# A change to a kernel

A Trainium2 kernel in raw Bass for eight cores. Each change is traced through the code before it is run; then its result is given, and at the end why.

## The inputs

From the reference program:

~~~python
D_MODEL = 1024
BATCH = 1
SEQ = 16384
DEPTH = 1
N_MEM = 256
D_MIX = D_MODEL
D_A = D_MIX // 2
D_B = D_MIX - D_A
CONV_A_W = 3
CONV_B_W = 31
D_IN_ALL = 3 * D_A + 2 * D_B
XA_HEADS = 4
XA_HEAD_DIM = D_MODEL // XA_HEADS
D_FF = int(math.ceil((8 * D_MODEL / 3) / 256) * 256)
RMS_EPS = 1e-6
LN_EPS = 1e-5
kernel_name = "hybrid_parallel_conv_groups_xattn_swiglu"
def setup_inputs(seed: int = 0) -> dict:
    key = jax.random.key(seed)
    ks = jax.random.split(key, 24)
    f32 = jnp.float32
    def w(k, shape, fan_in):
        return jax.random.normal(k, shape, f32) * (fan_in ** -0.5)
    def gain(k, n):
        return jnp.ones((n,), f32) + 0.05 * jax.random.normal(k, (n,), f32)
    return {
        "x": jax.random.normal(ks[0], (BATCH, SEQ, D_MODEL), f32),
        "mem": jax.random.normal(ks[1], (BATCH, N_MEM, D_MODEL), f32),
        "mix_pre_g": gain(ks[2], D_MODEL),
        "w_mix_in": w(ks[3], (D_MODEL, D_IN_ALL), D_MODEL),
        "conv_a_w": w(ks[4], (CONV_A_W, D_A), CONV_A_W),
        "conv_b_w": w(ks[5], (CONV_B_W, D_B), CONV_B_W),
        "conv_b_b": 0.02 * jax.random.normal(ks[6], (D_B,), f32),
        "ln_b_g": gain(ks[7], D_B),
        "ln_b_b": 0.02 * jax.random.normal(ks[8], (D_B,), f32),
        "w_mix_out": w(ks[9], (D_MIX, D_MODEL), D_MIX),
        "mix_post_g": gain(ks[10], D_MODEL),
        "xa_pre_g": gain(ks[11], D_MODEL),
        "mem_norm_g": gain(ks[12], D_MODEL),
        "w_q": w(ks[13], (D_MODEL, XA_HEADS * XA_HEAD_DIM), D_MODEL),
        "w_k": w(ks[14], (D_MODEL, XA_HEADS * XA_HEAD_DIM), D_MODEL),
        "w_v": w(ks[15], (D_MODEL, XA_HEADS * XA_HEAD_DIM), D_MODEL),
        "w_o": w(ks[16], (XA_HEADS * XA_HEAD_DIM, D_MODEL), XA_HEADS * XA_HEAD_DIM),
        "xa_post_g": gain(ks[17], D_MODEL),
        "ffn_pre_g": gain(ks[18], D_MODEL),
        "w_gate": w(ks[19], (D_MODEL, D_FF), D_MODEL),
        "w_up": w(ks[20], (D_MODEL, D_FF), D_MODEL),
        "w_down": w(ks[21], (D_FF, D_MODEL), D_FF),
        "ffn_post_g": gain(ks[22], D_MODEL),
    }
~~~

## The kernel

This version passes the check below. Parts that the changes do not touch are left out, as marked.

~~~python
from contextlib import ExitStack
import numpy as np
import concourse.bass as bass
import concourse.mybir as mybir
from concourse.bass_utils import run_bass_kernel_spmd
F32 = mybir.dt.float32
BF16 = mybir.dt.bfloat16
ALU = mybir.AluOpType
AF = mybir.ActivationFunctionType
AX = mybir.AxisListType
NCORES = 8
D = 1024
SEQ = 16384
TPC = SEQ // NCORES
NB = TPC // 128
FT = 512
NF = TPC // FT
HALO = 32
# ... lines 19 to 21 left out
P = 16
TAU = TPC // P
HT = HALO // P
TW = HT + TAU
COLS = P * TW
NQ = 5
QW = COLS // NQ
GC = 128 // P
NG = 512 // GC
# ... lines 31 to 34 left out
SM_LNG = 12
SM_LNB = 16
SM_G2 = 20
# ... lines 38 to 40 left out
SM_N = 52
SB_BASE = 17408
SB_END = 229344
class Waits:
# ... lines 45 to 47 left out
    def wait_ge(self, sem, v):
        if self.passed.get(sem.name, 0) < v:
            self.e.wait_ge(sem, v)
            self.passed[sem.name] = v
def build_program():
    nc = bass.Bass("TRN2", target_bir_lowering=False)
    dr = lambda name, shape, kind="ExternalInput", dt=F32: nc.dram_tensor(name, shape, dt, kind=kind).ap()
# ... lines 55 to 60 left out
    gain_d = dr("gains", [4, 128, D])
# ... lines 62 to 70 left out
    wo_d = dr("w_o", [128, 8, D])
# ... lines 72 to 76 left out
    GN_MIXPOST, GN_XAPOST, GN_FFPRE, GN_FFPOST = range(4)
    MUL, ADD, POW = ALU.mult, ALU.add, ALU.pow
    with ExitStack() as stack:
        def buf(name, shape, dt, off):
            nbytes = int(np.prod(shape[1:])) * (4 if dt == F32 else 2)
            assert SB_BASE + off + nbytes <= SB_END, (name, off)
            return nc.alloc_sbuf_tensor_at(name, list(shape), dt, offset=SB_BASE + off)
# ... lines 84 to 86 left out
        lns = buf("lns", [128, 160], F32, 41472)
        winc = buf("winc", [128, 4, 8, 256], BF16, 45056)
        ya = buf("ya", [128, NB, 4, 128], BF16, 45056)
        wsb = buf("wsb", [128, NG * ND * P], BF16, 204800)
        xTs = [buf("xTs%d" % i, [128, 8, QW], F32, o) for i, o in enumerate((61440, 77824, 91136))]
        zst = buf("zst", [128, NG, P, GC], BF16, 61440)
        yb = buf("yb", [128, NB, 4, 128], BF16, 61440)
        wconv = buf("wconv", [128, NG * ND, 128], BF16, 77824)
        sqs = buf("sq", [128, 8 * QW], F32, 104448)
# ... lines 96 to 105 stand in the diff
        hmT = buf("hmT", [128, 8, NMEM], BF16, 193824)
        ones = buf("ones", [128, 128], F32, 197920)
        zph = buf("zph", [128, NG, HT], BF16, 198432)
        mkb = buf("mkb", [128, GC], BF16, 198688)
        hh = buf("hh", [128, 8, HT, P], BF16, 198720)
# ... lines 111 to 119 stand in the diff
        xs = buf("xs", [128, 4, D], F32, 126976)
        h2T = buf("h2T", [128, 8, 128], BF16, 147456)
        pT = buf("pT", [128, 8, 128], BF16, 149504)
        pb = buf("pb", [128, 2, D], BF16, 151552)
        G3 = buf("G3", [128, D], F32, 155648)
# ... lines 125 to 139 left out
        sm = buf("sm", [128, SM_N], F32, o)
# ... lines 141 to 147 left out
        pp = [stack.enter_context(nc.psum_tensor("pp%d" % i, [128, 1024], F32)) for i in range(4)]
# ... lines 149 to 152 left out
        def sem(name):
            return stack.enter_context(nc.semaphore(name))
        l_xT = [[sem("l_xT%d_%d" % (i, k)) for k in range(5)] for i in range(3)]
        l_wc = [sem("l_wc%d" % c) for c in range(4)]
        l_wg = [sem("l_wg%d" % k) for k in range(4)]
        l_wb = sem("l_wb")
        l_wk, l_wv, l_wq, l_wo, l_wout = sem("l_wk"), sem("l_wv"), sem("l_wq"), sem("l_wo"), sem("l_wout")
        l_gu = [sem("l_gu%d" % j) for j in range(NJ)]
        l_wd = [sem("l_wd%d" % j) for j in range(NJ // 2)]
        l_x = [sem("l_x%d" % s) for s in range(8)]
        s_x = [sem("s_x%d" % s) for s in range(8)]
        l_sm, l_id, l_cb, l_wsm, l_zT, s_zh = (sem(n) for n in ("l_sm", "l_id", "l_cb", "l_wsm", "l_zT", "s_zh"))
        l_g1, l_g2, l_g3, l_g4 = sem("l_g1"), sem("l_g2"), sem("l_g3"), sem("l_g4")
        p_r, p_cv, p_glu, p_h, p_kv, p_b, p_zt, p_conv, p_nt = (sem(n) for n in (
            "p_r", "p_cv", "p_glu", "p_h", "p_kv", "p_b", "p_zt", "p_conv", "p_nt"))
        p_A, p_B, p_out, p_ta, p_sc, p_tp, p_t3, p_gu = (sem(n) for n in (
            "p_A", "p_B", "p_out", "p_ta", "p_sc", "p_tp", "p_t3", "p_gu"))
        a_sq, a_lg, a_r, a_cv, a_glu, a_kv, a_cat, a_zt, a_yb, a_am, a_bm = (sem(n) for n in (
            "a_sq", "a_lg", "a_r", "a_cv", "a_glu", "a_kv", "a_cat", "a_zt", "a_yb", "a_am", "a_bm"))
        a_sqp, a_sqa, a_sq3, a_exp, a_ta, a_t3, a_sg = (sem(n) for n in (
            "a_sqp", "a_sqa", "a_sq3", "a_exp", "a_ta", "a_t3", "a_sg"))
# ... lines 174 to 184 stand in the diff
        CVO += [(q, c) for q in range(2, NQ) for c in range(4)]
# ... lines 186 to 193 stand in the diff
        def ev_slot(n):
            return EVI[n] % 3
        def ev_used(n):
# ... lines 197 to 203 stand in the diff
            if 0 <= s - 3 < NB:
                OUTO.append(NB + s - 3)
            if 0 <= s - 4 < NB:
# ... lines 207 to 216 left out
                DXO.append(s)
            if 0 <= s - 2 < NB:
# ... lines 219 to 226 stand in the diff
        DXO += list(range(2 * NB, 3 * NB))
        for t in range(NF):
# ... lines 229 to 231 left out
        TO += [("f", B) for B in range(4, NB)]
        OUTI, RI, DXI = order(OUTO), order(RS), order(DXO)
        TBANK = {n: i % 2 for i, n in enumerate(TO)}
        PO = [("c",) + u for u in CVO]
        for n in GS:
            if n[0] == "kv":
                PO += [("kv", n[1], 0), ("kv", n[1], 1)]
            elif n[0] == "b":
# ... lines 240 to 250 stand in the diff
                PO.append(("gu", 0, 3))
            if 0 <= s - 3 < NB:
                PO.append(("p", NB + s - 3))
        for t in range(NF):
            PO += [("gu", t, j) for j in range(4 if t == 0 else 0, NJ)] + [("p", 2 * NB + 4 * t + b) for b in range(4)]
        PAIR = {n: 1 + i % 3 for i, n in enumerate(PO)}
        assert len(PAIR) == len(PO)
# ... lines 258 to 263 left out
        HS.update({("f", B): B % 2 for B in range(4, NB)})
        last, HS_BEFORE = {}, {}
        for n in HSO + [("f", B) for B in range(4, NB)]:
# ... lines 267 to 297 left out
            i = (RI[n] - 1) % NST
            return st[:, i, 0:1], st[:, i, 2:3]
# ... lines 300 to 306 stand in the diff
            return [(0, 2), (2, 4), (4, 6), (6, 7), (7, 8)] if t < 3 else [(0, 2), (2, 4), (4, 6), (6, 8)]
        def squares(t, k):
# ... lines 309 to 321 left out
        def pe_program(e):
# ... lines 323 to 344 left out
            def t8(src, n, freed):
                h = tbank(n, freed)
                q.wait_ge(d_c, C_IDENT)
# ... lines 348 to 350 left out
            def R(t):
                h = tbank(("R", t), (a_lg, t + 1))
                q.wait_ge(d_c, C_ONES)
                q.wait_ge(*summed(t, len(pieces(t))))
                mm(pp[0][:, h * 512:h * 512 + qn(t)], ones[:], acc[:, t % 2, 0:qn(t)], 0, 1).then_inc(p_r, 1)
            def cv_unit(t, c):
# ... lines 357 to 360 left out
                for n, kc in [(n, kc) for kc in range(8) for n in range(2)]:
                    q.wait_ge(d_h, 8 * t + kc + 1)
# ... lines 363 to 368 left out
            def glu(b):
# ... lines 370 to 374 left out
                if b is None:
                    q.wait_ge(d_c, C_HH)
                for n in range(2):
# ... lines 378 to 381 left out
                    i.then_inc(p_glu, 1)
                held[p] = ((a_glu, GI[n0]), (d_z, GI[n0]))
            def halo_z():
                p = pair(("hzp",))
                q.wait_ge(l_zT, 16 * HT)
                q.wait_ge(d_c, C_IDENT)
# ... lines 388 to 393 left out
            def kv(v):
                q.wait_ge(l_wv if v else l_wk, 16)
                q.wait_ge(d_h, 8 * NQ + 8)
                for h in range(2):
                    p = pair(("kv", v, h))
                    for e4 in range(4):
# ... lines 400 to 402 left out
                        for kc in range(8):
                            i = mm(pp[p][:, e4 * 256:(e4 + 1) * 256], wkv[:, kc, ec * 128:(ec + 1) * 128], hmT[:, kc, :], kc, 8)
                        i.then_inc(p_kv, 1)
                    held[p] = ((a_kv, 2 * v + h + 1), (a_kv, 2 * v + h + 1))
            def b_unit(c):
                q.wait_ge(l_wb, 16)
                for h in range(2):
                    p = pair(("b", c, h))
                    for n in range(2):
                        free(p, n)
                        s = 8 * h + 4 * n
                        for kc in range(8):
                            i = mm(pp[p][:, n * 512:(n + 1) * 512].rearrange("p (s t) -> p s t", t=TAU), winb[:, c, kc, :],
# ... lines 416 to 421 stand in the diff
                   (a_zt, k + 1)).then_inc(p_zt, 1)
# ... lines 423 to 429 stand in the diff
                        free(p, gg // 4)
                        q.wait_ge(d_wc, g // 4 + 1)
                    for d in range(ND):
                        i = mm(pp[p][:, gg * 128:(gg + 1) * 128], zp[:, g, HT - d:HT - d + TAU],
                               wconv[:, g * ND + d, :], d, ND)
                i.then_inc(p_conv, 1)
                held[p] = ((d_conv, k + 1), (d_conv, k + 1))
# ... lines 437 to 443 stand in the diff
                p = pair(("p", b))
                q.wait_ge(l_wout, 16)
                for n in range(2):
                    free(p, n)
                    for kc in range(8):
                        if kc < 4:
                            q.wait_ge(d_ya, 2 * kc + b // 8 + 1)
                            y = ya[:, b, kc, :]
                        else:
                            q.wait_ge(a_yb, 4 * (b // 4) + kc - 3)
                            y = yb[:, b, kc - 4, :]
                        i = mm(pp[p][:, n * 512:(n + 1) * 512], y, w_out[:, kc, n * 512:(n + 1) * 512], kc, 8)
                i.then_inc(p_out, 1)
                held[p] = ((d_t, DXI[b]), (d_t, DXI[b]))
            def a_mm(dc):
                p = pair(("A", dc))
                q.wait_ge(l_wq, 16)
                q.wait_ge(a_kv, 2)
# ... lines 462 to 467 left out
                i.then_inc(p_A, 1)
                fr = am_done(dc)
                held[p] = (fr, fr)
            def b_mm(rc):
                p = pair(("B", rc))
                q.wait_ge(l_wo, 16)
                q.wait_ge(a_kv, 4)
                for n in range(2):
                    free(p, n)
                    for e2 in range(2):
                        ec = 2 * (rc // 2) + e2
                        i = mm(pp[p][:, n * 512:(n + 1) * 512], VT[:, ec, (rc % 2) * 128:(rc % 2 + 1) * 128],
                               wo[:, ec, n * 512:(n + 1) * 512], e2, 2)
                i.then_inc(p_B, 1)
                fr = (d_bm, rc // 2 + 1) if rc % 2 else (a_bm, rc // 2 + 1)
                held[p] = (fr, fr)
# ... lines 484 to 486 left out
            def t3(B):
                q.wait_ge(d_h3, B + 1)
                t8(lambda kc: hst[HS[("f", B)]][:, kc * 128:(kc + 1) * 128], ("f", B), (a_t3, B + 1)).then_inc(p_t3, 1)
# ... lines 490 to 497 stand in the diff
                        m = mm(pp[p][:, n * 512:(n + 1) * 512], h2T[:, kc, :], Am[:, kc, n * 512:(n + 1) * 512], kc, 8)
                m.then_inc(p_sc, 1)
# ... lines 500 to 503 left out
            def attn(i):
                p = pair(("p", NB + i))
                q.wait_ge(d_pT, i + 1)
                q.wait_ge(a_bm, 4)
                q.wait_ge(d_bm, 4)
                for n in range(2):
                    free(p, n)
                    for kc in range(8):
                        m = mm(pp[p][:, n * 512:(n + 1) * 512], pT[:, kc, :], Bm[:, kc, n * 512:(n + 1) * 512], kc, 8)
# ... lines 513 to 525 left out
            def down(t, b):
                n0 = 2 * NB + 4 * t + b
                p = pair(("p", n0))
                for j in range(NJ):
                    q.wait_ge(d_a, NJ * t + j + 1)
                    q.wait_ge(l_wd[j // 2], 16)
                    for n in range(2):
                        if j == 0:
                            free(p, n)
                        m = mm(pp[p][:, n * 512:(n + 1) * 512], actb[:, acslot(j), b * 128:(b + 1) * 128],
# ... lines 536 to 543 left out
            for n in GS:
                if n[0] == "g":
                    glu(n[1])
                elif n[0] == "hz":
                    glu(None)
                elif n[0] == "hzp":
                    halo_z()
                elif n[0] == "kv":
# ... lines 552 to 586 stand in the diff
                    scores(s - 2)
                if s == 18:
# ... lines 589 to 598 left out
        def act_program(e):
            q = Waits(e)
            squared = [(a_sq, 0)]
            def junk_free(sem, v):
                q.wait_ge(*squared[0])
                squared[0] = (sem, v)
            def square(t, part=None):
                n = qn(t)
                for k, (k0, k1) in enumerate(pieces(t)):
# ... lines 608 to 610 left out
                    if t:
                        q.wait_ge(*summed(t - 1, takes(t - 1, k1 - 1 if t < NQ else 7)))
                    e.activation(out=sqs[:, k0 * n:k1 * n].rearrange("p (k n) -> p k n", n=n), in_=xTs[t % 3][:, k0:k1, 0:n],
                                 func=AF.Square).then_inc(a_sq, 1)
            def rstd_cols(t):
                n = qn(t)
                q.wait_ge(p_r, t + 1)
                q.wait_ge(d_c, C_EPS)
                if t >= 2:
                    q.wait_ge(d_h, 8 * (t - 1))
                e.activation(out=Rb[:, t % 2, 0:n], in_=pp[0][:, (t % 2) * 512:(t % 2) * 512 + n], func=AF.Ln,
                             bias=epsc[:, 1:2]).then_inc(a_lg, 1)
                q.wait_ge(a_lg, t + 1)
                e.activation(out=Rb[:, t % 2, 0:n], in_=Rb[:, t % 2, 0:n], func=AF.Exp, scale=-0.5).then_inc(a_r, 1)
# ... lines 625 to 627 left out
            def cv_ev(t, c):
# ... lines 629 to 631 left out
                e.activation(out=ev[:, ev_slot(n), 0:QW], in_=pp[PAIR[n]][:, 0:QW], func=AF.Copy).then_inc(a_cv, 1)
            def glu_ev(n):
                m = 128 if n[0] == "g" else HALO
                ev_free(n)
                q.wait_ge(p_glu, 2 * GI[n] - 1)
                e.activation(out=ev[0:m, ev_slot(n), :], in_=pp[PAIR[n]][0:m, 0:512], func=AF.Tanh, scale=0.5).then_inc(a_glu, 1)
            def kv_out(v):
                for h in range(2):
                    q.wait_ge(p_kv, 8 * v + 4 * h + 4)
                    q.wait_ge(d_wc, 16 if v else 0)
                    e.activation(out=(VT if v else KT)[:, h * 4:(h + 1) * 4, :], in_=pp[PAIR[("kv", v, h)]][:, :].rearrange(
                        "p (a n) -> p a n", a=4), func=AF.Copy).then_inc(a_kv, 1)
            def tap(c):
                q.wait_ge(o_cv, c + 1)
                if c:
                    q.wait_ge(d_ya, 2 * c)
# ... lines 648 to 655 stand in the diff
                                     "p (r t) -> p r t", t=TAU), func=AF.Silu,
                                 scale=sm[:, SM_LNG + c:SM_LNG + c + 1],
                                 bias=sm[:, SM_LNB + c:SM_LNB + c + 1]).then_inc(a_yb, 1)
            def post_sq(n):
# ... lines 660 to 663 left out
                e.activation(out=sgb[:, :] if n >= 2 * NB else junk[:, :], in_=pp[PAIR[("p", n)]][:, :], func=AF.Square,
                             scale=1.0 / 32.0, accum_out=rst(("p", n))[0]).then_inc(a_sqp, 1)
            def sqa(i):
                q.wait_ge(d_x, DXI[i])
                junk_free(a_sqa, i + 1)
                e.activation(out=junk[:, :], in_=xtile(("r", i)), func=AF.Square, scale=1.0 / 32.0,
                             accum_out=rst(("a", i))[0]).then_inc(a_sqa, 1)
            def sq3(B):
                if B < 4:
                    q.wait_ge(d_x, DXI[NB + B])
                    junk_free(a_sq3, B + 1)
                    e.activation(out=junk[:, :], in_=xtile(("r", B)), func=AF.Square, scale=1.0 / 32.0,
                                 accum_out=rst(("f", B))[0]).then_inc(a_sq3, 1)
                    return
                q.wait_ge(*loaded(("f", B)))
                q.wait_ge(*hs_read(HS_BEFORE[("f", B)]))
                e.activation(out=hst[HS[("f", B)]], in_=xtile(("f", B)), func=AF.Square, scale=1.0 / 32.0,
                             accum_out=rst(("f", B))[0]).then_inc(a_sq3, 1)
            def tac(i):
# ... lines 683 to 685 left out
                e.activation(out=h2T[:, :, :], in_=tbv(TBANK[("a", i)]).rearrange("p (k n) -> p k n", n=128),
                             func=AF.Copy).then_inc(a_ta, 1)
            def t3c(B):
                q.wait_ge(p_t3, B + 1)
# ... lines 690 to 693 left out
                e.activation(out=h3[t % 2][:, :, b * 128:(b + 1) * 128], in_=tbv(TBANK[("f", B)]).rearrange(
                    "p (k n) -> p k n", n=128), func=AF.Copy).then_inc(a_t3, 1)
            def softmax_exp(i):
# ... lines 697 to 700 left out
                for hd in range(4):
                    e.activation(out=pb[:, i % 2, hd * 256:(hd + 1) * 256], in_=pp[PAIR[("s", i)]][:, hd * 256:(hd + 1) * 256],
                                 func=AF.Exp, bias=mx[:, m, hd:hd + 1], accum_out=mx[:, m, 4 + hd:5 + hd]).then_inc(a_exp, 1)
            def silu_gu(t, j):
# ... lines 705 to 710 left out
                e.activation(out=sg[:, j % 2, :], in_=pp[PAIR[("gu", t, j)]][:, 0:512], func=AF.Silu).then_inc(a_sg, 1)
# ... lines 712 to 728 left out
            for t in range(2, NQ):
# ... lines 730 to 733 left out
                if t + 2 <= NQ:
                    square(t + 2, (0, 1))
                cv_ev(t, 3)
                if t + 2 <= NQ:
# ... lines 738 to 740 left out
            for n in GS:
                if n[0] in ("g", "hz"):
# ... lines 743 to 754 stand in the diff
            def am(dc):
# ... lines 756 to 767 stand in the diff
                if 0 <= s - 2 < NB:
                    tac(s - 2)
                if 0 <= s - 5 < 4:
                    t3c(s - 5)
                if s < NB:
# ... lines 773 to 788 stand in the diff
                    silu_gu(0, 3)
            for t in range(NF):
# ... lines 791 to 799 left out
        def dve_program(e):
# ... lines 801 to 821 left out
            def h_cols(t, k0, k1):
# ... lines 823 to 825 left out
                for kc in range(k0, k1):
                    g = (SM_GX if t < NQ else SM_GM) + kc
                    out = hT[:, kc, t * QW:(t + 1) * QW] if t < NQ else hmT[:, kc, :]
                    stt(out, xTs[t % 3][:, kc, 0:n], sm[:, g:g + 1], Rb[:, t % 2, 0:n], MUL, MUL).then_inc(d_h, 1)
            def cv_mul(t, c):
# ... lines 831 to 834 left out
                tt(cvx[:, c, o:o + QW], pp[PAIR[n]][:, 512:512 + QW], ev[:, ev_slot(n), 0:QW], MUL).then_inc(d_cv, 1)
            def glu_z(n):
                q.wait_ge(a_glu, GI[n])
                q.wait_ge(p_glu, 2 * GI[n])
                if n[0] == "g":
                    stt(zst[:, :, n[1], :], ev[:, ev_slot(n), :].rearrange("p (g c) -> p g c", c=GC), 1.0,
                        pp[PAIR[n]][:, 512:1024].rearrange("p (g c) -> p g c", c=GC), ADD, MUL).then_inc(d_z, 1)
                else:
                    stt(zh[:, :], ev[0:HALO, ev_slot(n), :], 1.0, pp[PAIR[n]][0:HALO, 512:1024], ADD, MUL).then_inc(d_z, 1)
            def build_wc(part):
# ... lines 845 to 848 left out
                q.wait_ge(d_c, C_MASK)
                q.wait_ge(p_r, NQ + 1)
                tt(wconv[:, a:a + gd, :].rearrange("p a (r c) -> p (a r) c", r=P),
                   mkb[:, :].unsqueeze(1).broadcast_to([128, R, GC]),
                   wsb[:, a * P:a * P + R].unsqueeze(2).broadcast_to([128, R, GC]), MUL).then_inc(d_wc, 1)
            def conv_a(c, k):
                if k == 1:
                    q.wait_ge(a_cat, c + 1)
                else:
                    q.wait_ge(d_cat, 2 * c + 1)
                ct = cat[:, :].rearrange("p (s t) -> p s t", t=TAU)
                stt(ct, cvx[:, c, :].rearrange("p (s t) -> p s t", t=TW)[:, k:k + P, HT:TW],
                    sm[:, SM_CAW + k * 4 + c:SM_CAW + k * 4 + c + 1], ct, MUL, ADD).then_inc(d_cat, 1)
            def b_mul(c, half=None):
                q.wait_ge(d_cat, 2 * c + 2)
                for h in (0, 1) if half is None else (half,):
                    q.wait_ge(p_b, 2 * c + h + 1)
                    tt(ya[:, 8 * h:8 * h + 8, c, :], pp[PAIR[("b", c, h)]][:, :].rearrange("p (s t) -> p s t", t=TAU),
                       cat[:, h * 1024:(h + 1) * 1024].rearrange("p (s t) -> p s t", t=TAU), MUL).then_inc(d_ya, 1)
            def stats(n):
                q.wait_ge(d_conv, 8)
                for r in range(4 * n, 4 * n + 4):
                    e.bn_stats(out=lns[:, r * 6:r * 6 + 6], in_=zc[:, r, :]).then_inc(d_st, 1)
                for r in range(4 * n, 4 * n + 4):
                    q.wait_ge(d_st, r + 1)
                    e.bn_aggr(out=lns[:, 96 + 2 * r:98 + 2 * r], in_=lns[:, r * 6:r * 6 + 6]).then_inc(d_ag, 1)
            def nbias(n):
                q.wait_ge(o_ln, n + 1)
                mv = lns[:, 96 + 8 * n:104 + 8 * n].rearrange("p (r k) -> p r k", k=2)
                stt(lns[:, 144 + 4 * n:148 + 4 * n], mv[:, :, 0], -1.0, lns[:, 128 + 4 * n:132 + 4 * n], MUL, MUL).then_inc(d_nb, 1)
            def norm(n):
                q.wait_ge(d_nb, n + 1)
                for r in range(4 * n, 4 * n + 4):
                    e.tensor_scalar(out=zc[:, r, :], in0=zc[:, r, :], scalar1=lns[:, 128 + r:129 + r],
                                    scalar2=lns[:, 144 + r:145 + r], op0=MUL, op1=ADD).then_inc(d_ln, 1)
            def post_gain(n, g, lg):
# ... lines 885 to 890 left out
                tt(tm_of(n)[:, :], pp[PAIR[("p", n)]][:, :], g[:, :], MUL).then_inc(d_t, 1)
            def post_add(n, x):
# ... lines 893 to 895 left out
                stt(xtile(x), tm_of(n)[:, :], rst(("p", n))[1], xtile(x), MUL, ADD).then_inc(d_x, 1)
            def ha(i):
# ... lines 898 to 901 left out
                e.tensor_scalar(out=hst[HS[("a", i)]], in0=xtile(("r", i)), scalar1=rst(("a", i))[1], scalar2=None,
                                op0=MUL).then_inc(d_ha, 1)
            def h3x(B):
                q.wait_ge(o_r, RI[("f", B)])
# ... lines 906 to 909 left out
                stt(hst[HS[("f", B)]], xtile(("r", B) if B < 4 else ("f", B)), rst(("f", B))[1], G2[:, :], MUL, MUL).then_inc(d_h3, 1)
# ... lines 911 to 919 left out
            def act_mul(t, j):
# ... lines 921 to 927 left out
                tt(actb[:, acslot(j), :], pp[PAIR[("gu", t, j)]][:, 512:1024], sg[:, j % 2, :], MUL).then_inc(d_a, 1)
            e.memset(ones[:], 1.0 / D).then_inc(d_c, 1)
            e.memset(epsc[:, 0:1], -0.5).then_inc(d_c, 1)
            e.memset(epsc[:, 1:2], RMS_EPS).then_inc(d_c, 1)
# ... lines 932 to 937 left out
            e.tensor_copy(out=ident[:], in_=idf[:]).then_inc(d_c, 1)
# ... lines 939 to 953 left out
            for t in range(2, NQ):
# ... lines 955 to 960 left out
            q.wait_ge(d_h, 8 * NQ)
            e.tensor_copy(out=hh[:, :, :, :], in_=hT[:, :, :].rearrange("p k (s t) -> p k t s", t=TW)[:, :, 0:HT, :]).then_inc(d_c, 1)
            e.tensor_copy(out=mkb[:], in_=sm[:, SM_MASK:SM_MASK + GC]).then_inc(d_c, 1)
# ... lines 964 to 970 stand in the diff
                    glu_z(n)
# ... lines 972 to 977 stand in the diff
                    build_wc(part)
                    part += 1
# ... lines 980 to 994 stand in the diff
                tt(zc[:, :, k * 64:(k + 1) * 64].rearrange("p r (g c) -> p g r c", c=GC),
# ... lines 996 to 1021 stand in the diff
                if 0 <= s - 4 < NB:
                    post_gain(NB + s - 4, G3, l_g3)
# ... lines 1024 to 1026 left out
                elif s < 19:
                    act_mul(0, s - NB)
                if 0 <= s - 3 < NB:
                    q.wait_ge(p_tp, s - 2)
# ... lines 1031 to 1042 stand in the diff
                    q.wait_ge(p_sc, s - 1)
                    e.tensor_reduce(out=mx[:, (s - 2) % 4, 0:4], in_=pp[PAIR[("s", s - 2)]][:, :].rearrange(
# ... lines 1045 to 1050 stand in the diff
                for j in range(NJ):
                    if t or j >= 4:
                        act_mul(t, j)
# ... lines 1054 to 1059 left out
        def pool_program(e):
            q = Waits(e)
            steps = [0]
            def rstd(n):
# ... lines 1064 to 1066 left out
                elif n[0] == "a":
# ... lines 1068 to 1074 left out
                q.wait_ge(d_c, C_POW)
# ... lines 1076 to 1088 left out
            def edge(c):
                q.wait_ge(d_cv, CI[(NQ - 1, c)])
                v = cvx[:, c, :].rearrange("p (s t) -> p s t", t=TW)
                e.tensor_copy(out=v[:, 0:2, HT:TW], in_=v[:, P:P + 2, HT - 1:TW - 1]).then_inc(o_cv, 1)
            def ln_rstd(n):
                mv = lns[:, 96 + 8 * n:104 + 8 * n].rearrange("p (r k) -> p r k", k=2)
                r = lns[:, 128 + 4 * n:132 + 4 * n]
                q.wait_ge(d_ag, 4 * n + 4)
                e.tensor_scalar(out=r, in0=mv[:, :, 1], scalar1=LN_EPS, scalar2=None, op0=ADD).then_inc(o_le, 1)
                q.wait_ge(o_le, n + 1)
                e.tensor_tensor(out=r, in0=r, in1=epsc[:, 0:1].broadcast_to([128, 4]), op=POW).then_inc(o_ln, 1)
# ... lines 1100 to 1118 left out
            add_squares(NQ)
            for c in range(4):
# ... lines 1121 to 1135 stand in the diff
                    rstd(("p", NB + s - 4))
# ... lines 1137 to 1144 stand in the diff
                if s == 16:
                    for m in (5, 6, 7, 8):
                        load_wd(m)
                if s == 18:
                    q.wait_ge(p_sc, NB)
                    for m in (1, 2, 3, 4):
                        load_wd(m)
                if 0 <= s - 4 < 4:
# ... lines 1153 to 1158 stand in the diff
            load_wd(0)
            for m in (9, 10):
                q.wait_ge(*stored(("x2", 12 + m - 9)))
# ... lines 1162 to 1168 left out
        def sp_program(e):
# ... lines 1170 to 1176 left out
            def columns(t):
                n = qn(t)
                for k, (k0, k1) in enumerate(pieces(t)):
                    src = xT_d[t, :, k0:k1, :] if t < NQ else memT_d[:, k0:k1, :]
                    e.dma_start(out=xTs[t % 3][:, k0:k1, 0:n], in_=src).then_inc(l_xT[t % 3][k], 16)
            columns(0)
            e.dma_start(out=sm[:], in_=small_d).then_inc(l_sm, 16)
# ... lines 1184 to 1187 left out
            for t in range(3, NQ + 1):
                q.wait_ge(d_h, 8 * (t - 2))
                columns(t)
            q.wait_ge(d_z, GI[("hz",)])
            for t in range(HT):
                e.dma_start(out=zh_d[t:t + 1, :].rearrange("t (s c) -> (t s) c", c=512), in_=zh[t * P:(t + 1) * P, :]).then_inc(s_zh, 16)
            q.wait_ge(s_zh, 16 * HT)
# ... lines 1195 to 1212 stand in the diff
                store(("x2", i), x2_d[i])
                if i + 8 < NB:
# ... lines 1215 to 1220 left out
            e.dma_start(out=G4[:], in_=gain_d[GN_FFPOST]).then_inc(l_g4, 16)
            for t in range(NF):
                if t + 1 < NF:
                    for b in range(4):
                        B = 4 * t + 4 + b
                        q.wait_ge(*stored(("x2", B)))
                        if t == 0:
                            q.wait_ge(*stored(("x2", 8 + b)))
                        else:
                            q.wait_ge(*stored(("out", B - 8)))
                        load(("f", B), x2_d[B])
                for b in range(4):
                    B = 4 * t + b
                    q.wait_ge(*stored(("x2", B)))
                    if t + 1 < NF:
                        q.wait_ge(d_h3, B + 5)
                    else:
                        q.wait_ge(*stored(("out", B - 4)))
                    load(("o", B), x2_d[B])
                    if b >= 2:
                        q.wait_ge(d_x, DXI[2 * NB + B - 2])
# ... lines 1242 to 1316 left out
~~~

## The check

Each version is built for the chip and then run in the instruction-level simulator with its race detector on. The run must end, and the outputs must be finite and agree with the reference within bounds. A version can fail by a data race, a semaphore race, a deadlock, NaN or inf, wrong values, a read of memory that it has not written, or a refusal by the build. The simulator fills memory that was never written with NaN and refuses most reads of bytes that still belong to an earlier tile. The race detector takes semaphore waits and drains, with what follows from them, as order. Queue order serves between TensorE's matmuls and transposes, except in the row-tile case below; on another engine it does not order a compute instruction's write after an earlier compute instruction's read, whatever the distance. It also counts as data races, when nothing orders them, two engines on one PSUM bank and 32-partition quadrant, reads included; two matmuls from different row tiles of one tiling mode into one bank and quadrant; and two Pool instructions in which different Q7 cores both read or both write the same 16 partitions, the cores being counted from each operand's start partition. A wait on an engine's compute instruction covers its earlier compute instructions. Most reads of SBUF or PSUM bytes last written under another tensor's name are refused, padding included.

## Change 1, to the kernel above

~~~diff
--- before.py
+++ after.py
@@ -96,10 +96,11 @@
         acc = buf("acc", [128, 2, 2 * QW], F32, 117760)
         zT = buf("zT", [HT, NG, P, GC], BF16, 110592)
         wkv = buf("wkv", [128, 8, D], BF16, 126976)
-        zp = buf("zp", [128, NG, TW], BF16, 126976)
-        wo = buf("wo", [128, 8, D], BF16, 126976)
+        zp = buf("zp", [128, NG, TW], BF16, 0)
+        wqT = buf("wqT", [128, 8, D], BF16, 126976)
         wing = buf("wing", [128, 8, D], BF16, 143616)
-        zc = buf("zc", [128, P, 512], BF16, 143616)
+        zc = buf("zc", [128, P, 512], BF16, 16640)
+        wo = buf("wo", [128, 8, D], BF16, 143616)
         cvx = buf("cvx", [128, 4, (2 + P) * TW], BF16, 160000)
         ev = buf("ev", [128, 3, 512], F32, 178720)
         cat = buf("cat", [128, TPC], F32, 184864)
@@ -111,9 +112,8 @@
         zh = buf("zh", [HALO, 512], BF16, 199232)
         KT = buf("KT", [128, 8, NMEM], BF16, 200704)
         idf = buf("idf", [128, 128], F32, 200704)
-        cb = buf("cb_s", [128, 512], F32, 204800)
+        cb = buf("cb_s", [128, 512], F32, 42112)
         VT = buf("VT", [128, 8, NMEM], BF16, 206848)
-        wqT = buf("wqT", [128, 8, D], BF16, 77824)
         Bm = buf("Bm", [128, 8, D], BF16, 77824)
         Am = buf("Am", [128, 8, D], BF16, 94208)
         w_out = buf("w_out_s", [128, 8, D], BF16, 110592)
@@ -174,11 +174,11 @@
         o_ac, o_cv, o_e, o_r, o_le, o_ln = (sem(n) for n in ("o_ac", "o_cv", "o_e", "o_r", "o_le", "o_ln"))
         d_c, d_ac, d_h, d_cv, d_z, d_wc, d_cat, d_ya = (sem(n) for n in (
             "d_c", "d_ac", "d_h", "d_cv", "d_z", "d_wc", "d_cat", "d_ya"))
-        d_conv, d_st, d_ag, d_nb, d_ln, d_am, d_bm = (sem(n) for n in (
-            "d_conv", "d_st", "d_ag", "d_nb", "d_ln", "d_am", "d_bm"))
+        d_conv, d_st, d_ag, d_nb, d_ln, d_am, d_bm, a_ln = (sem(n) for n in (
+            "d_conv", "d_st", "d_ag", "d_nb", "d_ln", "d_am", "d_bm", "a_ln"))
         d_t, d_x, d_ha, d_max, d_rec, d_p, d_pT, d_h3, d_a = (sem(n) for n in (
             "d_t", "d_x", "d_ha", "d_max", "d_rec", "d_p", "d_pT", "d_h3", "d_a"))
-        C_ONES, C_POW, C_EPS, C_IDENT, C_HH, C_MASK, C_G2, C_ZPH, C_ZP0 = range(1, 10)
+        C_ONES, C_POW, C_EPS, C_IDENT, C_HH, C_MASK, C_G2, C_ZPH, C_ZP0, C_ZP1 = range(1, 11)
         def order(names):
             return {n: i + 1 for i, n in enumerate(names)}
         CVO = [(0, 0), (0, 1), (0, 2), (1, 0), (1, 1), (1, 2), (0, 3), (1, 3)]
@@ -186,8 +186,8 @@
         CI = order(CVO)
         RAFTER = {(0, 2): 1, (0, 3): 2, (2, 1): 3, (3, 1): 4, (4, 1): 5}
         GS = [("g", 0), ("g", 1), ("g", 2), ("hz",), ("g", 3), ("g", 4), ("kv", 0), ("g", 5), ("g", 6), ("b", 0),
-              ("g", 7), ("g", 8), ("hzp",), ("g", 9), ("g", 10), ("g", 11), ("b", 1), ("g", 12), ("g", 13),
-              ("g", 14), ("g", 15), ("b", 2), ("kv", 1)]
+              ("g", 7), ("g", 8), ("hzp",), ("g", 9), ("g", 10), ("b", 1), ("g", 11), ("g", 12), ("g", 13), ("b", 2),
+              ("g", 14), ("kv", 1), ("g", 15), ("b", 3)]
         GI = order([n for n in GS if n[0] in ("g", "hz")])
         EV = [("c",) + u for u in CVO] + [n for n in GS if n[0] in ("g", "hz")]
         EVI = order(EV)
@@ -197,7 +197,8 @@
             return (d_z, GI[n]) if n in GI else (d_cv, CI[n[1:]])
         STEPS = range(20)
         OUTO, RS, TO, DXO = [], [], [("R", q) for q in range(6)], []
-        TO += [("z", k) for k in range(8)] + [("n", 0, 0), ("n", 0, 1), ("n", 1, 0), ("n", 1, 1)]
+        TO += [("z", k) for k in range(8)] + [("n", 0, 0), ("n", 0, 1)]
+        NSTEP = {2: 1, 5: 2, 7: 3}
         for s in STEPS:
             if s < NB:
                 OUTO.append(s)
@@ -219,8 +220,8 @@
                 TO.append(("a", s - 2))
             if 0 <= s - 5 < 4:
                 TO.append(("f", s - 5))
-            if s in (0, 1):
-                TO += [("n", s + 2, 0), ("n", s + 2, 1)]
+            if s in NSTEP:
+                TO += [("n", NSTEP[s], 0), ("n", NSTEP[s], 1)]
             if 0 <= s - 3 < NB:
                 TO.append(("p", s - 3))
         OUTO += list(range(2 * NB, 3 * NB))
@@ -240,11 +241,9 @@
                 PO += [("b", n[1], 0), ("b", n[1], 1)]
             else:
                 PO.append(n)
-        PO += [("conv", k) for k in range(8)] + [("b", 3, 0), ("b", 3, 1)] + [("A", dc) for dc in range(8)]
+        PO += [("conv", k) for k in range(8)] + [("A", dc) for dc in range(8)] + [("B", rc) for rc in range(8)]
         for s in range(19):
             PO.append(("p", s) if s < NB else ("gu", 0, s - NB))
-            if s in (1, 2):
-                PO += [("B", 4 * (s - 1) + k) for k in range(4)]
             if 0 <= s - 2 < NB:
                 PO.append(("s", s - 2))
             if s == 18:
@@ -300,7 +299,7 @@
         def tm_of(n):
             return tms[n // NB % 2]
         def am_done(dc):
-            return (d_am, (dc - 3) // 2) if dc in (5, 7) else (a_am, (1, 2, 3, 4, 5, 0, 6, 0)[dc])
+            return (d_am, 1) if dc == 5 else (a_am, dc + 1 if dc < 5 else dc)
         def qn(q):
             return QW if q < NQ else NMEM
         def pieces(t):
@@ -416,6 +415,8 @@
                                    hcols(kc, s, s + 4, HT, TW), kc, 8)
                     i.then_inc(p_b, 1)
                     held[p] = ((d_ya, 2 * c + h + 1), (d_ya, 2 * c + h + 1))
+                    if (c, h) == (3, 0):
+                        z_t(0)
             def z_t(k):
                 q.wait_ge(d_z, len(GI))
                 t8(lambda g: zst[:, 8 * k + g, :, :].rearrange("p s c -> p (s c)"), ("z", k),
@@ -423,7 +424,7 @@
             def conv(k):
                 p = pair(("conv", k))
                 q.wait_ge(a_zt, k + 1)
-                q.wait_ge(d_c, C_ZP0)
+                q.wait_ge(d_c, C_ZP1 if k else C_ZP0)
                 for gg in range(8):
                     g = k * 8 + gg
                     if gg % 4 == 0:
@@ -437,7 +438,7 @@
             def n_t(n, h):
                 def block(i):
                     c, r = 2 * h + i // 4, 4 * n + i % 4
-                    q.wait_ge(d_ln, r + 1)
+                    q.wait_ge(*((d_ln, r + 1) if n < 2 else (a_ln, r - 7)))
                     return zc[:, r, c * 128:(c + 1) * 128]
                 t8(block, ("n", n, h), (a_yb, 4 * n + 2 * h + 2)).then_inc(p_nt, 1)
             def outproj(b):
@@ -490,8 +491,8 @@
             def scores(i):
                 p = pair(("s", i))
                 q.wait_ge(a_ta, i + 1)
-                q.wait_ge(a_am, 6)
-                q.wait_ge(d_am, 2)
+                q.wait_ge(a_am, 7)
+                q.wait_ge(d_am, 1)
                 for n in range(2):
                     free(p, n)
                     for kc in range(8):
@@ -552,35 +553,31 @@
                     kv(n[1])
                 else:
                     b_unit(n[1])
-            z_t(0)
             z_t(1)
             for k in range(8):
                 conv(k)
                 if k + 2 < 8:
                     z_t(k + 2)
-            b_unit(3)
             for dc in range(8):
-                if dc == 1:
-                    n_t(0, 0)
-                    n_t(0, 1)
                 a_mm(dc)
-            n_t(1, 0)
-            n_t(1, 1)
+            n_t(0, 0)
+            n_t(0, 1)
+            for rc in range(8):
+                b_mm(rc)
             for s in range(19):
+                if s == 2:
+                    outproj(s)
                 if 0 <= s - 2 < NB:
                     ta(s - 2)
                 if 0 <= s - 5 < 4:
                     t3(s - 5)
-                if s < NB:
+                if s < NB and s != 2:
                     outproj(s)
-                else:
+                elif s >= NB:
                     gu(0, s - NB)
-                if s in (0, 1):
-                    n_t(s + 2, 0)
-                    n_t(s + 2, 1)
-                if s in (1, 2):
-                    for rc in range(4 * (s - 1), 4 * s):
-                        b_mm(rc)
+                if s in NSTEP:
+                    n_t(NSTEP[s], 0)
+                    n_t(NSTEP[s], 1)
                 if 0 <= s - 3 < NB:
                     tp(s - 3)
                 if 0 <= s - 2 < NB:
@@ -648,8 +645,13 @@
                 e.activation(out=cat[:, :].rearrange("p (s t) -> p s t", t=TAU),
                              in_=cvx[:, c, :].rearrange("p (s t) -> p s t", t=TW)[:, 0:P, HT:TW], func=AF.Identity,
                              scale=sm[:, SM_CAW + c:SM_CAW + c + 1]).then_inc(a_cat, 1)
-            def silu(n):
-                for c in range(4):
+            def norm(n):
+                q.wait_ge(d_nb, n + 1)
+                for r in range(4 * n, 4 * n + 4):
+                    e.activation(out=zc[:, r, :], in_=zc[:, r, :], func=AF.Identity, scale=lns[:, 128 + r:129 + r],
+                                 bias=lns[:, 144 + r:145 + r]).then_inc(a_ln, 1)
+            def silu(n, cs=range(4)):
+                for c in cs:
                     q.wait_ge(p_nt, 2 * n + c // 2 + 1)
                     e.activation(out=yb[:, 4 * n:4 * n + 4, c, :],
                                  in_=tbv(TBANK[("n", n, c // 2)])[:, (c % 2) * 512:(c % 2 + 1) * 512].rearrange(
@@ -743,12 +745,11 @@
                     glu_ev(n)
                 elif n[0] == "kv":
                     kv_out(n[1])
-                elif n[0] == "b":
+                elif n[0] == "b" and n[1] < 3:
                     tap(n[1] + 1)
             for k in range(8):
                 q.wait_ge(p_zt, k + 1)
-                q.wait_ge(a_kv, 4)
-                q.wait_ge(p_kv, 16)
+                q.wait_ge(p_b, 8 if k else 7)
                 e.activation(out=zp[:, k * 8:(k + 1) * 8, HT:TW], in_=tbv(TBANK[("z", k)]).rearrange("p (g t) -> p g t", t=TAU),
                              func=AF.Copy).then_inc(a_zt, 1)
             q.wait_ge(d_c, C_G2)
@@ -756,12 +757,17 @@
                 q.wait_ge(p_A, dc + 1)
                 e.activation(out=Am[:, dc, :], in_=pp[PAIR[("A", dc)]][:, :], func=AF.Copy,
                              scale=sm[:, SM_G2 + dc:SM_G2 + dc + 1]).then_inc(a_am, 1)
-            am(0)
-            am(1)
-            silu(0)
-            for dc in (2, 3, 4, 6):
+            def bm(rc):
+                q.wait_ge(p_B, rc + 1)
+                e.activation(out=Bm[:, rc, :], in_=pp[PAIR[("B", rc)]][:, :], func=AF.Copy).then_inc(a_bm, 1)
+            for dc in (0, 1, 2, 3, 4, 6, 7):
                 am(dc)
-            silu(1)
+            bm(0)
+            silu(0, (0, 1))
+            bm(2)
+            silu(0, (2, 3))
+            bm(4)
+            bm(6)
             for s in STEPS:
                 if 0 <= s - 4 < NB:
                     post_sq(NB + s - 4)
@@ -773,16 +779,14 @@
                     post_sq(s)
                 elif s < 19:
                     silu_gu(0, s - NB)
-                if s in (0, 1):
-                    silu(s + 2)
+                if s in NSTEP:
+                    silu(NSTEP[s])
                 if 0 <= s - 4 < 4:
                     sq3(s - 4)
-                if s in (1, 2):
-                    for rc in (4 * (s - 1), 4 * (s - 1) + 2):
-                        q.wait_ge(p_B, rc + 1)
-                        e.activation(out=Bm[:, rc, :], in_=pp[PAIR[("B", rc)]][:, :], func=AF.Copy).then_inc(a_bm, 1)
                 if s < NB:
                     sqa(s)
+                if s in (4, 6):
+                    norm(s // 2)
                 if 0 <= s - 2 < NB:
                     softmax_exp(s - 2)
                 if s == 18:
@@ -964,7 +968,7 @@
             e.tensor_scalar(out=sm[:, SM_G2:SM_G2 + 8], in0=sm[:, SM_G2:SM_G2 + 8], scalar1=1.0 / 16, scalar2=None,
                             op0=MUL).then_inc(d_c, 1)
             parts = {("g", 2): 1, ("g", 3): 1, ("g", 4): 1, ("kv", 0): 2, ("g", 5): 1, ("g", 6): 1, ("g", 7): 1, ("g", 8): 1,
-                     ("g", 9): 1, ("g", 10): 2, ("g", 11): 1, ("g", 12): 1, ("g", 13): 1, ("b", 1): 1}
+                     ("hzp",): 1, ("g", 9): 1, ("b", 1): 1, ("g", 10): 1, ("g", 11): 1, ("g", 12): 1, ("g", 13): 1}
             part = 0
             for n in GS:
                 if n[0] in ("g", "hz"):
@@ -972,6 +976,14 @@
                 elif n[0] == "hzp":
                     q.wait_ge(p_h, 1)
                     e.tensor_copy(out=zph[:, :, :], in_=pp[PAIR[n]][:, 0:NG * HT].rearrange("p (g t) -> p g t", t=HT)).then_inc(d_c, 1)
+                elif n == ("b", 3):
+                    q.wait_ge(p_b, 7)
+                    q.wait_ge(d_c, C_ZPH)
+                    e.tensor_copy(out=zp[:, 0:8, 0:HT], in_=zph[:, 0:8, :]).then_inc(d_c, 1)
+                    b_mul(3, 0)
+                    q.wait_ge(p_b, 8)
+                    e.tensor_copy(out=zp[:, 8:NG, 0:HT], in_=zph[:, 8:NG, :]).then_inc(d_c, 1)
+                    b_mul(3, 1)
                 elif n[0] == "b":
                     b_mul(n[1])
                 for k in range(parts.get(n, 0)):
@@ -980,15 +992,15 @@
                 if n == ("g", 1):
                     conv_a(0, 1)
                     conv_a(0, 2)
-                elif n == ("g", 9):
+                elif n == ("g", 8):
                     conv_a(1, 1)
                     conv_a(1, 2)
-                elif n == ("g", 14):
+                elif n == ("g", 12):
                     conv_a(2, 1)
                     conv_a(2, 2)
-            q.wait_ge(p_kv, 16)
-            q.wait_ge(d_c, C_ZPH)
-            e.tensor_copy(out=zp[:, :, 0:HT], in_=zph[:, :, :]).then_inc(d_c, 1)
+                elif n == ("kv", 1):
+                    conv_a(3, 1)
+                    conv_a(3, 2)
             q.wait_ge(l_cb, 16)
             for k in range(8):
                 q.wait_ge(p_conv, k + 1)
@@ -996,26 +1008,22 @@
                    pp[PAIR[("conv", k)]][:, :].rearrange("p (g r c) -> p g r c", r=P, c=GC),
                    cb[:, k * 64:(k + 1) * 64].rearrange("p (g c) -> p g c", c=GC).unsqueeze(2).broadcast_to(
                        [128, 8, P, GC]), ADD).then_inc(d_conv, 1)
-                if k in (1, 4):
-                    conv_a(3, 1 if k == 1 else 2)
+            def bm(rc):
+                q.wait_ge(p_B, rc + 1)
+                e.tensor_copy(out=Bm[:, rc, :], in_=pp[PAIR[("B", rc)]][:, :]).then_inc(d_bm, 1)
             stats(0)
-            b_mul(3, 0)
+            q.wait_ge(p_A, 6)
+            e.tensor_scalar(out=Am[:, 5, :], in0=pp[PAIR[("A", 5)]][:, :], scalar1=sm[:, SM_G2 + 5:SM_G2 + 6],
+                            scalar2=None, op0=MUL).then_inc(d_am, 1)
             nbias(0)
             norm(0)
-            b_mul(3, 1)
             stats(1)
+            bm(1)
+            bm(3)
             nbias(1)
             norm(1)
-            for dc in (5, 7):
-                q.wait_ge(p_A, dc + 1)
-                e.tensor_scalar(out=Am[:, dc, :], in0=pp[PAIR[("A", dc)]][:, :], scalar1=sm[:, SM_G2 + dc:SM_G2 + dc + 1],
-                                scalar2=None, op0=MUL).then_inc(d_am, 1)
-            stats(2)
-            nbias(2)
-            norm(2)
-            stats(3)
-            nbias(3)
-            norm(3)
+            bm(5)
+            bm(7)
             for s in STEPS:
                 if 0 <= s - 3 < NB:
                     p_norm(s - 3)
@@ -1031,12 +1039,10 @@
                     if s > 3:
                         q.wait_ge(p_out, OUTI[NB + s - 4])
                     e.tensor_copy(out=pT[:, :, :], in_=tbv(TBANK[("p", s - 3)]).rearrange("p (k n) -> p k n", n=128)).then_inc(d_pT, 1)
-                if s in (1, 2):
-                    for rc in (4 * (s - 1) + 1, 4 * (s - 1) + 3):
-                        q.wait_ge(p_B, rc + 1)
-                        e.tensor_copy(out=Bm[:, rc, :], in_=pp[PAIR[("B", rc)]][:, :]).then_inc(d_bm, 1)
                 if s < NB:
                     post_add(s, ("r", s))
+                if s in (4, 6):
+                    nbias(s // 2)
                 if 0 <= s - 4 < 4:
                     h3x(s - 4)
                 if 0 <= s - 2 < NB:
@@ -1045,6 +1051,8 @@
                         "p (h n) -> p h n", h=4), axis=AX.X, op=ALU.max, negate=True).then_inc(d_max, 1)
                 if s < NB:
                     ha(s)
+                if s in (3, 5):
+                    stats((s + 1) // 2)
                 if s == 18:
                     act_mul(0, 3)
             for t in range(NF):
@@ -1121,15 +1129,15 @@
                 edge(c)
             q.wait_ge(p_kv, 8)
             e.dma_start(out=wkv[:], in_=wv_d).then_inc(l_wv, 16)
-            q.wait_ge(p_conv, 3)
+            q.wait_ge(p_kv, 16)
             e.dma_start(out=wqT[:], in_=wq_d).then_inc(l_wq, 16)
+            q.wait_ge(p_glu, 2 * len(GI))
+            e.dma_start(out=wo[:], in_=wo_d).then_inc(l_wo, 16)
             q.wait_ge(p_conv, 8)
             e.dma_start(out=w_out[:], in_=wout_d).then_inc(l_wout, 16)
-            e.dma_start(out=wo[:], in_=wo_d).then_inc(l_wo, 16)
-            for n in range(4):
-                ln_rstd(n)
-            q.wait_ge(p_b, 8)
-            GUL = {s: [s - 1] for s in range(1, 12)}
+            ln_rstd(0)
+            ln_rstd(1)
+            GUL = {1: [0], 2: [1], 3: [2], 4: [3], 8: [4, 5], 9: [6, 7], 10: [8, 9], 11: [10]}
             GUL.update({12: [11, 15], 13: [12, 16], 14: [13], 15: [17], 16: [14, 18]})
             for s in STEPS:
                 if 0 <= s - 4 < NB:
@@ -1137,8 +1145,8 @@
                 if s < NB:
                     rstd(("p", s))
                 for j in GUL.get(s, []):
-                    if j == 10:
-                        q.wait_ge(d_ln, 16)
+                    if j == 4:
+                        q.wait_ge(p_nt, 8)
                     if j >= 11:
                         q.wait_ge(p_out, OUTI[4 * ((j - 11) % 4) + 3])
                     load_gu(j)
@@ -1153,6 +1161,8 @@
                     rstd(("f", s - 4))
                 if s < NB:
                     rstd(("a", s))
+                if s in (3, 5):
+                    ln_rstd((s + 1) // 2)
             q.wait_ge(p_out, OUTI[2 * NB - 1])
             for j in range(19, NJ):
                 load_gu(j)
@@ -1195,18 +1205,18 @@
             q.wait_ge(p_r, NQ + 1)
             for t in range(HT):
                 e.dma_start(out=zT[t:t + 1, :, :, :], in_=zh_d[t:t + 1, :].rearrange("t (s g c) -> t g s c", g=NG, c=GC)).then_inc(l_zT, 16)
-            q.wait_ge(d_wc, 16)
+            q.wait_ge(d_h, 8 * NQ + 8)
             e.dma_start(out=cb[:], in_=cb_d).then_inc(l_cb, 16)
             q.wait_ge(d_cat, 8)
             e.dma_start(out=G1[:], in_=gain_d[GN_MIXPOST]).then_inc(l_g1, 16)
             q.wait_ge(d_ya, 8)
             for b in range(4):
                 load(("r", b), x_d[b])
-            q.wait_ge(p_nt, 8)
-            e.dma_start(out=G3[:], in_=gain_d[GN_XAPOST]).then_inc(l_g3, 16)
-            q.wait_ge(p_B, 8)
+            q.wait_ge(p_A, 8)
             for b in range(4, 8):
                 load(("r", b), x_d[b])
+            q.wait_ge(p_B, 8)
+            e.dma_start(out=G3[:], in_=gain_d[GN_XAPOST]).then_inc(l_g3, 16)
             e.dma_start(out=G2[:], in_=gain_d[GN_FFPRE]).then_inc(l_g2, 16)
             for i in range(NB):
                 q.wait_ge(d_x, DXI[NB + i])
~~~

### Trace

**Step 1. The hunks.**
1. Buffers: `zp` to 0, `wqT` to 126976, `zc` to 16640, `wo` to 143616, `cb` to 42112.
2. New semaphore `a_ln` and constant `C_ZP1`=10.
3. `GS` reordered, now containing `("b", 3)`. `TO` and `PO` follow, with `NSTEP` {2:1, 5:2, 7:3}.
4. `am_done`: only dc 5 on the Vector engine.
5. PE: `z_t(0)` inside `b_unit(3)`, B before the steps, `n_t` spread out, `outproj(2)` before `ta(0)`.
6. ACT: new `norm`, `silu` split, `bm` moved.
7. DVE: split halo copy, `parts`, `conv_a` places, `bm`, and late `stats`/`nbias`.
8. Pool: load waits, `GUL`, late `ln_rstd`. SP: waits for `cb`, x tiles and G3.

**Step 2. Sizes.** TAU=128, HT=2, TW=130, QW=416, NG=64. `zp` takes 64·130·2=16640 bytes, 0..16640. `zc` takes 16384, to 33024. `cb` takes 42112..44160, directly after `lns` (41472+640). The buffers below 41472 are in left-out lines. An `hT` of [128, 8, 2080] bf16 would take 33280 bytes, and the code indexes it that way; offset 0 is inferred.

**Step 3. Does the early `zp` write hit `hT` still being read?** With `hT` at 0, row kc=0 spans 4160 bytes and segment s starts at 260·s. At `p_b`≥7, unit (3,0) has read segments 0..7. Unit (3,1) still reads segments 8..15, from byte 2080 up. The DVE writes `zp[:, 0:8, 0:HT]` and ACT writes groups 0..7; both end at or before 8·260=2080, so they are disjoint. The other groups wait for `p_b` 8. All `glu` units precede `("b", 3)` on PE, whose matmuls complete in order according to the Trainium skill. The DVE's own earlier `hh` read is covered by `q.wait_ge(d_c, C_ZPH)`.

**Step 4. Counts of `d_c`.** The halo copies give 9 and 10. `conv(0)` waits for C_ZP0 and the others for C_ZP1, which matches the groups each one reads.

**Step 5. `parts`.** The sum is 3+2+4+7=16, as before. `zT` starts 32768 bytes into `wconv`. If the 16 parts are equal (3072 bytes), index 10 is the first to overlap it. That part falls at `("g", 9)`, after the DVE waited for `p_h`. `kv_out(1)` waits for `d_wc` 16, and the last part is at g13, earlier in `GS`. No cycle.

**Step 6. `tap` and `conv_a` chain.** `tap(1)` at b0 needs `d_ya` 2. `conv_a(1)` is at g8, `b_mul(1)` at b1, `tap(2)` at b1, `conv_a(2)` at g12, `b_mul(2)` at b2, `tap(3)` at b2, `conv_a(3)` at kv1, `b_mul(3)` at b3. Each follows its producer.

**Step 7. What else used `d_cat` 8?** SP loads G1 after `q.wait_ge(d_cat, 8)`. Formerly `conv_a(3, 2)` came after every `glu_z`. Now it comes at `("kv", 1)`, before `glu_ev` and `glu_z` of `("g", 15)`, so `ev` (178720..184864) is still live. If G1 overlaps `ev`, this is a race. G1's offset is in lines left out. `cvx` (160000..178720) is dead at `d_cat` 8 and is the natural home for a load with that wait. The x tiles that follow wait for `d_ya` 8, which covers g15. This stays open.

**Step 8. `wqT` and `wo`.** `wkv` is last read by kv(1), and the load waits for `p_kv` 16. `wing` spans exactly 143616..160000. Its last read is g15, and the load waits for `p_glu` 34=2·17. `wo` covers `h2T`, `pT`, `pb` and G3. `tac(0)` follows `ta(0)`, which PE issues after all B; softmax follows scores; G3 waits for `p_B` 8. x tiles 4..7 go over `wqT` after `p_A` 8. `Am` and `Bm` over `wconv` are written after `p_A`/`p_B`, later than all conv.

**Step 9. A and B releases.** ACT order 0,1,2,3,4,6,7 gives `a_am` 1..7; `am_done(6)`=6, `am_done(7)`=7, and dc 5 gives `d_am` 1. `scores` waits for 7 and 1. B0 takes A5's pair: the DVE frees it after `stats(0)`. B4 needs `d_bm` 1, issued after `stats(1)`. B5 needs ACT `bm(2)`, after `silu(0, (0, 1))`, whose `n_t(0, 0)` precedes B on PE. `outproj(0)` takes B5's pair, freed by `bm(5)` after `norm(1)`; `nbias(1)` needs `o_ln` 2, given by Pool before the steps. No cycle.

**Step 10. ACT `norm`.** At s=3 the DVE runs `stats(2)` last, and Pool runs `ln_rstd(2)` after `rstd(("a", 3))`. At s=4 `nbias(2)` follows `post_add(4)`, and ACT `norm(2)` follows `sqa(4)`. `d_nb` carries `bn_stats` reads, the Pool result (through `o_ln`) and `d_conv`. Scale and bias are [128,1] fp32 pointers, legal for ACTIVATE. PE at s=5 waits for `a_ln` r−7: 1..4; at s=7, 5..8. `a_yb` reaches 12 before `outproj(8)` and 16 before `outproj(12)`.

**Step 11. Transpose banks.** `TO` gives n00, n01, a0, n10, n11, then a1, matching PE. n11 needs `tac(0)`, which ACT runs before `silu(1)`. At s=5: a3, f0, n20, n21, p2; `tac(3)` and `t3c(0)` come before `silu(2)`. `outproj(2)` uses no transpose bank. `PO` matches PE order.

**Step 12. Weight loads.** If `load_gu(j)` fills 4096·j (hidden, but j 10 formerly waited for `d_ln`), j 0..3 cover `zp`, after `p_conv` 8. From j=4 they wait for `p_nt` 8, which PE reaches at s=7 and which implies `a_ln` 8, hence the last `lns` reads. Pool reaches this wait at s=8. The removed `p_b` 8 wait is implied by `p_conv` 8.

**Step 13. `cb`.** It waits for `d_h` 8·NQ+8. If `Rb` (3328 bytes) is what lay at 41472, that covers its last reads. The DVE reads `cb` after `l_cb`.

**Step 14. Weighing.** The riskiest new access that the printed code settles is `zp` over `hT` during `b_unit(3)`, closed by `q.wait_ge(p_b, 8 if k else 7)` and the 2080-byte split. The G1 load of step 7 is the one possible race, depending on an unseen offset; its wait suits a place in `cvx`. Counts, pairs and cross-engine order agree everywhere else. The forecast is a pass, with a data race on `ev` as the alternative.

Verdict before the run: it passes the check (chance of passing: 66 in 100).

### Result

The version passed the check.

## Why change 1 passed

A near version deadlocked:

~~~text
DeadlockException: Deadlock detected!
simulate(): machine quiescent with 5 timeline(s) still parked — deadlock:
  Core 0: ACT waits for DVE, DVE waits for PE, PE waits for ACT.
  Core 0: ACT is stuck at I-5680 (EventSemaphore, just before kernel.py:671): d_x (Sem246) is 7 and must be >= 8. DVE I-6753 (TensorScalarPtr, kernel.py:807) would add 1, but comes 5 instructions after I-6748, where DVE is stuck; 40 more instructions would add to it.
[cut]
~~~

From that version to this one:

~~~diff
--- before.py
+++ after.py
@@ -780,10 +780,10 @@
                 elif s < 19:
                     silu_gu(0, s - NB)
+                if s in NSTEP:
+                    silu(NSTEP[s])
                 if 0 <= s - 4 < 4:
                     sq3(s - 4)
                 if s < NB:
                     sqa(s)
-                if s in NSTEP:
-                    silu(NSTEP[s])
                 if s in (4, 6):
                     norm(s // 2)
~~~

The fault lies in where `silu(2)` stands at step s=5. `TO` alternates two banks: there it lists a3, f0, n20, n21, p2, so p2 takes n20's bank. That bank is released by `(a_yb, 4 * n + 2 * h + 2)`, which is 10, and only ACT's `silu(2)` raises it that far. The passing version issues `silu(NSTEP[s])` before `sq3` and `sqa(s)`.

In the near version it comes after `sqa(s)`. `sqa(5)` waits on `q.wait_ge(d_x, DXI[i])`. The DVE raises that count in `post_add(5)`, behind `q.wait_ge(p_tp, s - 2)`, which is 3. PE must issue `tp(2)` for it, and `tp(2)` needs n20's bank, which `silu(2)` releases. That closes the circle the message names: ACT waits for DVE, DVE for PE, PE for ACT.

The count fits: four adds in steps 0 to 3, two in step 4, one more in step 5 make 7, and `post_add(5)` would be the eighth. One plus the 40 further adds completes the 48. The printed part of the message does not name the DVE and PE waits; the order in the code leaves `p_tp` and n20's bank for them.

The rule is from the code: an engine queue runs in order, so a release must not stand behind a wait that depends on it. At s=2 the same order is harmless, since no `tp` is issued there. A run on a chip: not run.

The trace in hindsight. The forecast was right, but the deciding place was not tested. Step 11 listed a3, f0, n20, n21, p2 and checked that `tac(3)` and `t3c(0)` precede `silu(2)`; it did not ask what p2 needs, nor place `sqa(5)` relative to `silu(2)`. Step 14 then chose `zp` over `hT` as the riskiest access.

One false detail, step 12: "j 0..3 cover `zp`". At the assumed 4096 bytes each they end at 16384, while `zp` ends at 16640; j=4 takes the rest, behind `p_nt` 8.

Steps 2, 3, 7, 12 and 13 rested on left-out offsets of `hT`, G1, the weights and `Rb`. The pass settles step 7's doubt for the simulator: no race was reported on `ev`.

To carry over. When work that frees a rotating PSUM bank is moved on an engine's queue, follow the bank to its next user and check that no wait ahead of the release depends on that user, at each step where the move applies.
